# A change to a kernel

A Trainium2 kernel in raw Bass. Each change is traced through the code before it is run; then its result is given, and at the end why.

## The inputs

From the reference program:

~~~python
D_MODEL = 1024
BATCH = 1
SEQ = 1024
DEPTH = 2
DEC_BATCH = 8
DEC_SEQ = 4
PAST_LEN = 2048
PAGE_SIZE = 128
N_A_LAYERS = DEPTH // 2
N_B_LAYERS = DEPTH - N_A_LAYERS
SSM_GROUP = 16
SSM_GROUPS = D_MODEL // SSM_GROUP
SSM_STATE = 64
DT_MIN = 1e-3
DT_MAX = 1e-1
HEAD_DIM = 64
HEADS_PER_BRANCH = D_MODEL // HEAD_DIM
KV_HEADS_PER_BRANCH = 4
Q_PER_KV = HEADS_PER_BRANCH // KV_HEADS_PER_BRANCH
BRANCHES = ((128, 1), (512, 4), (2048, 16))
N_BRANCH = len(BRANCHES)
Q_WIDTH = N_BRANCH * HEADS_PER_BRANCH * HEAD_DIM
KV_WIDTH = N_BRANCH * 2 * KV_HEADS_PER_BRANCH * HEAD_DIM
ATTN_OUT = HEADS_PER_BRANCH * HEAD_DIM
D_FF = 4 * D_MODEL
ROPE_THETA = 10000.0
NORM_EPS = 1e-6
MAX_Q_BLOCK = 128
kernel_name = "yoco_s5_dilated_swa_decode_step"
~~~

The reference program's inputs, by name, type and shape:

~~~text
x_prompt: float32 [1, 1024, 1024]
x_sample: float32 [8, 4, 1024]
cache_kv_w128: float32 [8, 128, 2, 4, 64]
cache_kv_w512: float32 [8, 512, 2, 4, 64]
cache_kv_w2048: float32 [8, 2048, 2, 4, 64]
state_ssm_re: float32 [1, 8, 64, 64]
state_ssm_im: float32 [1, 8, 64, 64]
norm_mix: float32 [2, 1024]
norm_ffn: float32 [2, 1024]
ssm_a_re: float32 [1, 64, 64]
ssm_a_im: float32 [1, 64, 64]
ssm_log_dt: float32 [1, 64]
ssm_b_re: float32 [1, 64, 64, 16]
ssm_b_im: float32 [1, 64, 64, 16]
ssm_c_re: float32 [1, 64, 16, 64]
ssm_c_im: float32 [1, 64, 16, 64]
ssm_d: float32 [1, 1024]
w_glu: float32 [1, 1024, 2048]
kv_norm: float32 [1024]
w_kv: float32 [1024, 1536]
w_q: float32 [1, 1024, 3072]
w_o: float32 [1, 1024, 1024]
w_up: float32 [2, 1024, 4096]
w_down: float32 [2, 4096, 1024]
final_norm: float32 [1024]
~~~

## The kernel

This version passes the check below. Parts that the changes do not touch are left out, as marked.

~~~python
import concourse.bass as bass
from concourse import mybir
from contextlib import ExitStack
F32 = mybir.dt.float32
F32R = mybir.dt.float32r
ACT = mybir.ActivationFunctionType
ALU = mybir.AluOpType
AX = mybir.AxisListType
D = 1024
SEQ = 1024
NS, TS = 8, 4
NSMP = NS * TS
NT = SEQ + NSMP
KT = D // 128
TG, TW = 3, NT // 3
G, PST, GC = 64, 64, 16
NQ = G // 2
L = 8
NCH = SEQ // L
# ... lines 20 to 22 left out
EPS = 1e-6
# ... lines 24 to 26 left out
H_AT = 0
# ... lines 28 to 33 left out
HIDL_AT = HIDH_AT + 4 * NT * 4
RAW_AT = HIDL_AT + 4 * NT * 4
# ... lines 36 to 45 left out
class Chain:
    def __init__(self, eng, sem, n=0):
        self.eng, self.sem, self.n = eng, sem, n
    def __call__(self, ins):
        self.n += 1
        ins.then_inc(self.sem, 1)
# ... lines 52 to 61 left out
        self.ps = ctx.enter_context(nc.psum_tensor("PS", [128, 8, 512], F32))
# ... lines 63 to 80 left out
    def at(self, name, shape, dt, offset):
        return self.nc.alloc_sbuf_tensor_at(name, shape, dt, offset=self.base + offset)
    def dram(self, name, shape):
        return self.nc.dram_tensor(name, shape, F32).ap()
class Ahead:
# ... lines 86 to 89 left out
    def load(self, sp, slot=None):
        for at, dst, src in self.loads:
            if slot is None or at == slot:
                sp.dma_start(dst, src).then_inc(self.w_in[at], 16)
    def hi(self, act, slot=None):
        for s in range(2) if slot is None else (slot,):
            act.wait_ge(self.w_in[s], self.per_slot)
            self.nc.scalar.activation(self.m.wh[:, s, :], self.m.raw[:, s, :], ACT.Copy).then_inc(self.w_hi, 1)
    def lo(self, dve, slot=None):
        for s in range(2) if slot is None else (slot,):
            dve.wait_ge(self.w_hi, s + 1)
            self.nc.vector.tensor_tensor(self.m.wl[:, s, :], self.m.raw[:, s, :], f32(self.m.wh[:, s, :]),
                                         ALU.subtract).then_inc(self.w_lo, 1)
# ... lines 103 to 105 left out
class Norm:
    def __init__(self, nc, m, gain, at, frees=0, sums=0):
# ... lines 108 to 110 left out
        self.x_free, self.x_hi, self.x_lo, self.squared, self.gathered, self.parts, self.summed, self.mean, self.final = m.norm_signals
# ... lines 112 to 116 left out
    def hi(self, act, k):
        scale = 1.0 if self.gain is None else self.m.gain[:, self.gain, k:k + 1]
        self.nc.scalar.activation(self.m.xh[:, k, :], self.m.h[:, k, :], ACT.Copy, scale=scale).then_inc(self.x_hi, 1)
    def lo(self, dve, k):
        m = self.m
        dve.wait_ge(self.x_hi, self.at8 + k + 1)
        if self.gain is None:
            ins = self.nc.vector.tensor_tensor(m.xl[:, k, :], m.h[:, k, :], f32(m.xh[:, k, :]), ALU.subtract)
        else:
            ins = self.nc.vector.scalar_tensor_tensor(out=m.xl[:, k, :], in0=m.h[:, k, :], scalar=m.gain[:, self.gain, k:k + 1],
                                                      in1=f32(m.xh[:, k, :]), op0=ALU.mult, op1=ALU.subtract)
        ins.then_inc(self.x_lo, 1)
# ... lines 129 to 141 left out
    def split_sum(self, dve):
# ... lines 143 to 145 left out
        self.nc.vector.tensor_tensor(self.sqr[:, 1, :], self.sq[:, 1, :], f32(self.sqr[:, 0, :]), ALU.subtract).then_inc(self.parts, 1)
    def sum_up(self, pe, outs):
        pe.wait_ge(self.parts, self.at2 + 2)
        for out, lo in outs:
# ... lines 150 to 152 left out
        mm.then_inc(self.summed, 1)
# ... lines 154 to 177 left out
def mlp_phase(nc, m, block, phase, ahead, norm, free, w_up, w_down, tail):
# ... lines 179 to 181 left out
    sig = Signals(m, phase)
# ... lines 183 to 209 left out
    def _(act):
        def split_hi(c, j):
            act.wait_ge(w_in[j % 2], 16 * (2 * c + j // 2) + 16)
            nc.scalar.activation(m.wh[:, j % 2, :], m.raw[:, j % 2, :], ACT.Copy).then_inc(w_hi, 1)
# ... lines 214 to 232 left out
    def _(dve):
        def split_lo(c, j):
            dve.wait_ge(w_hi, 4 * c + j + 1)
            nc.vector.tensor_tensor(m.wl[:, j % 2, :], m.raw[:, j % 2, :], f32(m.wh[:, j % 2, :]),
                                    ALU.subtract).then_inc(w_lo, 1)
        def mean(part):
            dve.wait_ge(norm.summed, norm.sums + part + 1)
            if part == 0:
                ins = nc.vector.tensor_scalar(m.rs[:, 0:SEQ].rearrange("p (b n) -> p b n", b=2), m.ps[:, 6:8, :], 1.0 / D, EPS,
                                              ALU.mult, ALU.add)
            else:
                ins = nc.vector.tensor_scalar(m.rs[:, SEQ:NT], m.ps[:, 6, 0:NSMP], 1.0 / D, EPS, ALU.mult, ALU.add)
            ins.then_inc(norm.mean, 1)
        norm.split_sum(dve)
        def body(c):
            first = isinstance(c, int) and c == 0
            for j in range(4):
                if j < 2:
                    for i in (2 * j, 2 * j + 1):
# ... lines 252 to 258 left out
                        nc.vector.tensor_tensor(m.hidl[:, i, :], m.tmp[:, 1, :], f32(m.hidh[:, i, :]),
                                                ALU.subtract).then_inc(hid_lo, 1)
# ... lines 261 to 337 left out
    sig = Signals(m, phase)
# ... lines 339 to 341 left out
def mix_product_phase(nc, m, block, phase, w, gated, ahead, norm, w_next, before=None, ready=None):
    NB = KT if gated else KT // 2
    sig = Signals(m, phase)
# ... lines 345 to 373 left out
    def _(act):
        def split_hi(b2, s):
            act.wait_ge(w_in[s], per_load * b2 + per_load)
            nc.scalar.activation(m.wh[:, s, :], m.raw[:, s, :], ACT.Copy).then_inc(w_hi, 1)
# ... lines 378 to 403 left out
    def _(dve):
        def split_lo(n, s):
            dve.wait_ge(w_hi, n + 1)
            nc.vector.tensor_tensor(m.wl[:, s, :], m.raw[:, s, :], f32(m.wh[:, s, :]),
                                    ALU.subtract).then_inc(w_lo, 1)
# ... lines 409 to 496 left out
SEG = 8
NSEG = NCH // SEG
# ... lines 499 to 502 left out
class S5Mem:
    def __init__(self, m):
        at = m.at
# ... lines 506 to 512 left out
        self.urs = at("URS", [NS, (G + 2) * TS * GC], F32, XS_AT)
        self.xs = at("XS", [128, NCH + 1, 2, NQ], F32, XS_AT)
        self.bblk = at("BBLK", [128, NQ, 2, 32], F32, RAW_AT)
        self.ksb = at("KSB", [128, KT, 128], F32, RAW_AT + 8192)
        self.ysr = at("YSR", [128, KT, TS, 32], F32, XR_AT)
        self.stmp = at("STMP", [128, 2, NS, NQ], F32, WT_AT)
        self.u2 = at("U2", [128, G * UC + 24], F32, U2_AT)
        self.sxt = at("SXT", [NS, TS, D], F32, RAW_AT)
        self.cst = at("CST", [128, 2, 8, PST], F32, XS_AT + 16896)
        self.braw = at("BRAW", [128, 2, NQ, GC], F32, XS_AT + 20992)
        self.arow = at("AROW", [NQ, 3, 128], F32, XS_AT + 25088)
        self.dgr = at("DGR", [NQ, 2, 32], F32, XS_AT + 26624)
        self.ldt = at("LDT", [NQ, 2], F32, XS_AT + 26880)
        self.h0r = at("H0R", [128, 2, 2, 128], F32, XS_AT + 27136)
        self.grow = at("GROW", [1, 2, NQ * GC], F32, XS_AT + 29184)
        self.grows = at("GROWS", [48, 128], F32, XS_AT + 33280)
        self.xr = [at("XR", [128, 2, 512], F32, XR_AT), at("XR2", [128, 2, 512], F32, RAW_AT + 12288)]
        self.pt = at("PT", [128, 2, SEG, NQ], F32, XR_AT + 4096)
        self.strow = at("STROW", [128, 6, 128], F32, XR_AT)
        self.gs = at("GS", [128, KT, NSMP], F32, GS_AT)
        self.pw = at("PW", [128, 2, 9, NQ], F32, PW_AT)
        self.cri = at("CRI", [128, 2, NQ, GC], F32, CRI_AT)
        self.lam = at("LAM", [128, 2, 2, NQ], F32, LAM_AT)
# ... lines 536 to 544 stand in the diff
        self.pa = at("PA", [128, 1024], F32, H_AT + 12288)
        self.pb = at("PB", [128, 1024], F32, H_AT + 16384)
        self.bb = at("BB", [128, 2, NQ, GC], F32, H_AT + 20480)
        self.junk = at("JUNK", [128, 2, D], F32, H_AT + 24576)
        self.one = at("ONE", [1, 64], F32, H_AT + 32768)
        self.dgmask = at("DGMASK", [32, GC], F32, H_AT + 33024)
    def xr_of(self, u):
        return self.xr[u % 4 // 2][:, u % 2]
    def states(self, lo):
        return self.xs[:, lo:lo + NCH].rearrange("p (s i) a q -> p s i a q", i=SEG)
# ... lines 555 to 558 left out
def bc(ap, axis, n):
    v = ap.unsqueeze(axis)
    shape = list(v.shape)
    shape[axis] = n
    return v.to_broadcast(shape)
class S5:
    def __init__(self, nc, m, s):
        sig = Signals(m, "s5")
# ... lines 567 to 570 left out
        self.dt_row, self.row_t, self.h_t, self.c_t, self.gb_t, self.step_v, self.act_v, self.c_kept, self.params = (
            sig(n) for n in ("dt_row", "row_t", "h_t", "c_t", "gb_t", "step_v", "act_v", "c_kept", "params"))
        self.sq_smp, self.local, self.carried, self.k_out = (sig(n) for n in ("sq_smp", "local", "carried", "k_out"))
        self.squared, self.rs_step, self.root, self.u_rows, self.u_smp, self.u_zero, self.b_zero = (
            sig(n) for n in ("squared", "rs_step", "root", "u_rows", "u_smp", "u_zero", "b_zero"))
        self.u_turned, self.u_kept, self.s_turned, self.us_kept, self.et_ready, self.et_turned, self.e_kept = (
            sig(n) for n in ("u_turned", "u_kept", "s_turned", "us_kept", "et_ready", "et_turned", "e_kept"))
        self.inc_done, self.inc_kept, self.w_ready, self.t_zero = (sig(n) for n in ("inc_done", "inc_kept", "w_ready", "t_zero"))
        self.xr_in = [sig(f"xr_in{b}") for b in range(4)]
# ... lines 580 to 586 stand in the diff
        pe.wait_ge(self.gelu, 2 * k + 2)
        for t in range(L):
            mm = self.nc.tensor.transpose(self.m.ps[:, 2 * (k % 3) + t // 4, 128 * (t % 4):128 * (t % 4) + 128], self.s.y1[:, k, t, :], self.m.ident[:])
        mm.then_inc(self.y_turned, 1)
def s5_phase(nc, m, block, s, f, a, outs, ahead):
    ps = m.ps
    S = lambda i: s.scr[:, i, :]
    xp = a["x_prompt"][0].rearrange("(p t) d -> p t d", p=128)
    xs_rows = a["x_sample"].rearrange("n t d -> (n t) d")
    UNITS = 2 * (L + 1)
    OWN_KEPT = range(3, KT - 1)
    def unit(u):
        return u % (L + 1), 1 - u // (L + 1)
    def h_rows(u):
        return 128 if unit(u)[0] < L else NSMP
    def set_of(x):
        return slice(TS, TS + L) if x else slice(0, TS)
    def bank4(lo, n):
        return ps[:, lo:lo + n, :].rearrange("p b n -> p (b n)")
    def y_view(k, r):
        return s.y1[:, k].rearrange("p t (x r c) -> p r x t c", r=2, c=GC)[:, r]
    @block.sync
    def _(sp):
        sp.dma_start(m.ident[:], a["c_ident"]).then_inc(f.ident_in, 16)
        for i, n in enumerate(("re", "im")):
            sp.dma_start(s.arow[:, i, :], a["ssm_a_" + n][0].rearrange("(q r) p -> q (r p)", r=2)).then_inc(f.row_in, 16)
        sp.dma_start(s.ldt[:], a["ssm_log_dt"][0].rearrange("(q r) -> q r", r=2)).then_inc(f.row_in, 16)
        for i, n in enumerate(("ssm_d", "norm_mix")):
            sp.dma_start(s.dgr[:, i, :], a[n][0].rearrange("(q x) -> q x", x=32)).then_inc(f.row_in, 16)
        sp.dma_start(s.sxt[:], a["x_sample"]).then_inc(f.smp_in, 16)
        for t in range(L):
            sp.dma_start(s.xt[:, t, :], xp[:, t, :]).then_inc(f.x_in[t // 2], 16)
        sp.wait_ge(f.t_zero, 1)
        sp.wait_ge(f.k_kept, 4)
        tv = s.t[:].rearrange("p (m x r) n -> p m x r n", x=4, r=2)
        for t in range(L):
# ... lines 623 to 630 stand in the diff
            sp.dma_start(outs[8 + i].rearrange("a b (q r) p -> (a b q) (r p)", r=2), s.strow[0:NQ, i, :]).then_inc(f.st_out, 16)
            ov = outs[10 + i].rearrange("a n (q r) p -> (a n q) (r p)", r=2)
            for j in range(2):
                sp.dma_start(ov[128 * j:128 * j + 128, :], s.strow[:, 2 + 2 * i + j, :]).then_inc(f.st_out, 16)
        sp.wait_ge(f.st_out, 96)
    @block.gpsimd
    def _(pool):
        pool.dma_start(s.grow[:], a["norm_mix"][0:1].rearrange("l (q r c) -> l r q c", r=2, c=GC)).then_inc(f.g_in, 16)
        for i, n in enumerate(("re", "im")):
            pool.dma_start(s.braw[:, i], a["ssm_b_" + n][0].rearrange("(q r) p c -> (r p) q c", r=2)).then_inc(f.b_in, 16)
        for i, n in enumerate(("re", "im")):
            pool.dma_start(s.cst[:, i], a["ssm_c_" + n][0].rearrange("(b g) c p -> (g c) b p", g=8)).then_inc(f.c_in, 16)
        for i, n in enumerate(("re", "im")):
            hv = a["state_ssm_" + n][0].rearrange("n (q r) p -> (n q) (r p)", r=2)
            pool.dma_start(s.h0r[:, i], hv.rearrange("(j x) y -> x j y", j=2)).then_inc(f.h_in, 16)
        for i, n in enumerate(("norm_mix", "norm_ffn")):
# ... lines 647 to 649 left out
        step = Chain(pool, f.rs_step)
        for x in range(2):
# ... lines 652 to 654 left out
            else:
                pool.wait_ge(f.squared, L)
# ... lines 657 to 665 left out
        pool.wait_ge(f.u_rows, L)
# ... lines 667 to 669 left out
        def load_x(u):
            t, half = unit(u)
            src = xp[:, t, :] if t < L else xs_rows
            pool.dma_start(s.xr_of(u)[0:h_rows(u), :], src[:, 512 * half:512 * half + 512]).then_inc(f.xr_in[u % 4], 16)
# ... lines 674 to 676 left out
        pool.wait_ge(f.inc_done, NQ)
        nc.gpsimd.memset(s.t[:], 0.0).then_inc(f.t_zero, 1)
        pool.wait_ge(f.t_zero, 1)
        pool.wait_ge(f.inc_kept, NQ // 2)
        lam4 = [bc(s.pw[:, i, 4, :], 1, NS) for i in range(2)]
        for i, op in enumerate((ALU.subtract, ALU.add)):
# ... lines 683 to 685 left out
            ins = nc.gpsimd.tensor_tensor(s.sx[:, i], s.sx[:, i], s.stmp[:, 0], ALU.add)
            if i == 0:
                step(ins)
        ins.then_inc(f.s_state, 1)
        for u in range(4, UNITS):
            pool.wait_ge(f.h_turned, u - 3)
            load_x(u)
    @block.scalar
    def _(act):
# ... lines 695 to 717 left out
        def keep_e(ch):
            act.wait_ge(f.et_turned, ch + 1)
            nc.scalar.activation(s.e[:, 4 * ch:4 * ch + 4].rearrange("p q i s -> p (q i s)"), bank4(6, 2), ACT.Copy).then_inc(f.e_kept, 1)
        def keep_u(b):
            act.wait_ge(f.u_turned, b + 1)
            nc.scalar.activation(s.u2v()[:, 4 * b:4 * b + 4, 0:NCH], ps[:, b % 4, :].rearrange("p (g j) -> p g j", j=NCH),
                                 ACT.Copy).then_inc(f.u_kept, 1)
        def keep_sample():
# ... lines 726 to 730 left out
            nc.scalar.activation(s.u2v()[0:64, G - 1, NCH + NS:UC], ps[0:64, 5, 0:NS], ACT.Copy).then_inc(f.us_kept, 1)
        def keep_increments(p):
# ... lines 733 to 736 left out
            nc.scalar.activation(s.sx[:, :, :, 2 * p:2 * p + 2].rearrange("p i n q -> p n i q"), v[:, NCH:NCH + NS],
                                 ACT.Copy).then_inc(f.inc_kept, 1)
# ... lines 739 to 751 left out
        for r, half in enumerate((slice(0, 64), slice(64, 128))):
            for i in range(2):
                src = ps[half, 2 + 2 * i:4 + 2 * i, :].rearrange("p b (q r c) -> p (b q) r c", r=2, c=GC)[:, :, r, :]
                nc.scalar.activation(s.cri[half, i], src, ACT.Copy, scale=-1.0 if i else 1.0).then_inc(f.c_kept, 1)
        act.wait_ge(f.h_t, 1)
        nc.scalar.activation(s.h0[:].rearrange("p i n q -> p (i n q)"), ps[:, 1, :], ACT.Copy)
        nc.scalar.activation(m.gain[:].rearrange("p a k -> p (a k)")[:, 0:48], ps[:, 7, 0:48], ACT.Copy).then_inc(f.c_kept, 1)
# ... lines 759 to 768 left out
        act.wait_ge(f.u_rows, L)
# ... lines 770 to 773 left out
            if ch == 0:
                keep_sample()
        for p in range(16):
            keep_increments(p)
        for b in range(4):
            act.wait_ge(f.k_done, b + 1)
            nc.scalar.activation(s.ksb[:, 2 * b:2 * b + 2].rearrange("p m n -> p (m n)"),
                                 ps[:, 4 + b % 2, 0:256], ACT.Copy).then_inc(f.k_kept, 1)
# ... lines 782 to 806 stand in the diff
                                 ps[:, 6 + r, :].rearrange("p (k t c) -> p k t c", k=KT, c=GC),
                                 ACT.Gelu_apprx_tanh).then_inc(f.ys_rows, 1)
        act.wait_ge(f.ys_turned, 1)
        nc.scalar.activation(s.gs[:].rearrange("p k (n t) -> p k t n", t=TS),
                             bank4(6, 2).rearrange("p (k t x) -> p k t x", k=KT, t=TS)[:, :, :, 0:NS], ACT.Copy).then_inc(f.ys_kept, 1)
        ahead.hi(act, 0)
        act.wait_ge(f.ys_kept, 1)
        for k in range(KT + 1):
            if k == 6:
                ahead.hi(act, 1)
            if k < KT:
                for r in range(2):
                    if k in OWN_KEPT:
                        act.wait_ge(f.summed, 2 * (k - OWN_KEPT[0]) + r + 1)
                        src = y_view(k, r)
                    else:
                        act.wait_ge(f.y_done, k + 1)
                        src = ps[:, 2 * (k % 3) + r, :].rearrange("p (x t c) -> p x t c", x=4, c=GC)
                    nc.scalar.activation(y_view(k, r), src, ACT.Gelu_apprx_tanh).then_inc(f.gelu, 1)
            if k:
                act.wait_ge(f.y_turned, k)
                nc.scalar.activation(m.xh[:, k - 1, SEQ:NT], s.gs[:, k - 1], ACT.Copy)
                nc.scalar.activation(m.xh[:, k - 1, 0:SEQ], bank4(2 * ((k - 1) % 3), 2), ACT.Copy).then_inc(f.x_hi, 1)
    @block.vector
    def _(dve):
        step = Chain(dve, f.step_v)
# ... lines 833 to 846 left out
        nc.vector.tensor_tensor(s.dgmask[:], m.ident[0:32, 0:GC], m.ident[0:32, GC:2 * GC], ALU.add).then_inc(f.set0, 1)
# ... lines 848 to 855 left out
        for part in PI_PARTS:
# ... lines 857 to 910 left out
        def make_e(ch):
            qs = slice(4 * ch, 4 * ch + 4)
# ... lines 913 to 915 left out
            for i, (x, y, op) in enumerate(((0, 1, ALU.subtract), (1, 0, ALU.add))):
# ... lines 917 to 920 left out
                ins = nc.vector.tensor_tensor(s.et[:, ch % 2, :, i], v(s.pa), v(s.pb), op)
                if i == 0:
                    step(ins)
            ins.then_inc(f.et_ready, 1)
# ... lines 925 to 928 left out
        for r in range(2):
            half = slice(64 * r, 64 * r + 64)
            nc.vector.tensor_copy(s.bblk[half, :, :, 16 * r:16 * r + 16], s.bb[half].rearrange("p i q c -> p q i c")).then_inc(f.params, 1)
        dve.wait_ge(f.c_kept, 5)
        dve.wait_ge(f.u_turned, 16)
        for ch in range(4):
            qs = slice(8 * ch, 8 * ch + 8)
            v = lambda ap: ap[:].rearrange("p (q t c) -> p q t c", q=8, t=L)
            pv = [bc(s.pw[:, i, 1:9, qs].rearrange("p t q -> p q t"), 3, GC) for i in range(2)]
            cr, nci = (bc(s.cri[:, i, qs, :], 2, L) for i in range(2))
            for i, (x, z, op) in enumerate(((cr, nci, ALU.add), (nci, cr, ALU.subtract))):
                nc.vector.tensor_tensor(v(s.pa), pv[0], x, ALU.mult)
                step(nc.vector.tensor_tensor(v(s.pb), pv[1], z, ALU.mult))
                ins = nc.vector.tensor_tensor(s.w[:, qs, i], v(s.pa), v(s.pb), op)
                if i == 0:
                    step(ins)
            ins.then_inc(f.w_ready, 1)
            dve.wait_ge(f.w_ready, ch + 1)
        for i in range(2):
            nc.vector.tensor_copy(s.pt[:, i, 0, :], s.pw[:, i, 8, :])
            nc.vector.tensor_copy(s.lam[:, 0, i], s.pw[:, 0, 8, :])
        nc.vector.tensor_copy(s.lam[:, 1, 0], s.pw[:, 1, 8, :])
        step(nc.vector.tensor_scalar(s.lam[:, 1, 1], s.pw[:, 1, 8, :], -1.0, None, ALU.mult))
# ... lines 952 to 963 stand in the diff
            lam = bc(s.lam[:].rearrange("p b a q -> p b (a q)"), 1, NSEG)
            step(nc.vector.tensor_tensor(tt[:].rearrange("p s b a q -> p s b (a q)"), lam, x, ALU.mult))
            step(nc.vector.tensor_tensor(after[:, :, i], after[:, :, i], tt[:, :, 0], ALU.add))
            ins = nc.vector.tensor_tensor(after[:, :, i], after[:, :, i], tt[:, :, 1, ::-1], ALU.add)
            if i < SEG - 1:
                step(ins)
        ins.then_inc(f.local, 1)
        dve.wait_ge(f.local, 1)
        dve.wait_ge(f.s_state, 1)
        for j in range(SEG, NCH, SEG):
            step(nc.vector.tensor_tensor(s.ct[:], s.lam_seg[:], bc(s.xs[:, j], 1, 2), ALU.mult))
            step(nc.vector.tensor_tensor(s.xs[:, j + SEG], s.xs[:, j + SEG], s.ct[:, 0], ALU.add))
            ins = nc.vector.tensor_tensor(s.xs[:, j + SEG], s.xs[:, j + SEG], s.ct[:, 1, ::-1], ALU.add)
            if j < NCH - SEG:
                step(ins)
        ins.then_inc(f.carried, 1)
        def keep_states():
            dve.wait_ge(f.st_t, 1)
            dve.wait_ge(f.h_kept, UNITS)
            nc.vector.tensor_copy(s.strow[0:NQ, 0:2, :].rearrange("p i n -> p (i n)"), ps[0:NQ, 6, 0:256])
            nc.vector.tensor_copy(s.strow[:, 2:6, :].rearrange("p i n -> p (i n)"), ps[:, 7, :]).then_inc(f.st_kept, 1)
        def low(k):
            dve.wait_ge(f.x_hi, k + 1)
            nc.vector.tensor_tensor(m.xl[:, k, SEQ:NT], s.gs[:, k], f32(m.xh[:, k, SEQ:NT]), ALU.subtract)
            nc.vector.tensor_tensor(m.xl[:, k, 0:SEQ], bank4(2 * (k % 3), 2), f32(m.xh[:, k, 0:SEQ]), ALU.subtract).then_inc(f.x_lo, 1)
            if k == 3:
                ahead.lo(dve, 0)
        def sum_own(k):
            dve.wait_ge(f.y_done, k + 1)
            for r in range(2):
                v = ps[:, 2 * (k % 3) + r, :].rearrange("p (x t c) -> p x t c", x=4, c=GC)
                nc.vector.tensor_tensor(y_view(k, r), v, y_view(k, r), ALU.add).then_inc(f.summed, 1)
# ... lines 996 to 1023 stand in the diff
    @block.tensor
    def _(pe):
        tr = nc.tensor.transpose
        pe.wait_ge(f.ident_in, 16)
        pe.wait_ge(f.dt_row, 1)
        for i in range(3):
            tr(ps[:, 0, 32 * i:32 * i + 32], s.arow[:, i, :], m.ident[0:NQ, 0:NQ])
        tr(ps[0:32, 0, 96:128], s.dgr[:, 0, :], m.ident[0:NQ, 0:NQ]).then_inc(f.row_t, 1)
# ... lines 1032 to 1059 left out
        def turn_u(b):
            if b == 0:
                pe.wait_ge(f.u_rows, L)
# ... lines 1063 to 1097 left out
        pe.wait_ge(f.params, 2)
        for b in range(4):
            pe.wait_ge(f.w_ready, b + 1)
            if b >= 2:
                pe.wait_ge(f.k_kept, b - 1)
            for mq in range(2 * b, 2 * b + 2):
# ... lines 1104 to 1112 left out
                for i in range(2):
                    for x in range(4):
                        q = 4 * mq + x
                        mm = nc.tensor.matmul(out[x][:, GC:128], s.bblk[:, q, i, :], s.w[:, q, i, 0:L - 1, :].rearrange("p t c -> p (t c)"),
                                              start=(i == 0), stop=(i == 1))
            mm.then_inc(f.k_done, 1)
        def sample_out(k, x, r, n):
            return ps[32 * x:32 * x + n, 6 + r, 64 * k:64 * k + 64]
        def turn_x(u):
            n = h_rows(u)
            pe.wait_ge(f.xr_in[u % 4], 16 * (u // 4 + 1))
            if u >= 4:
                pe.wait_ge(f.h_kept, u - 3)
            else:
                pe.wait_ge(f.inc_kept, NQ // 2)
            for k in range(4):
                mm = tr(ps[:, u % 4, 128 * k:128 * k + n], s.xr_of(u)[0:n, 128 * k:128 * k + 128], m.ident[0:n, 0:n])
            mm.then_inc(f.h_turned, 1)
        def take_u(k):
            if k in OWN_KEPT:
                if k - 3 in OWN_KEPT:
                    pe.wait_ge(f.own_kept, 2 * (k - 3 - OWN_KEPT[0]) + 2)
            elif k > 3:
                pe.wait_ge(f.x_lo, k - 2)
            for j in range(8):
                g = 8 * k + j
# ... lines 1139 to 1148 stand in the diff
                for x in range(4):
                    g = 8 * k + 2 * x + r
# ... lines 1151 to 1159 stand in the diff
                    for x in range(4):
                        half, q = slice(64 * r, 64 * r + 64), 4 * k + x
# ... lines 1162 to 1168 stand in the diff
        for k in range(KT):
            for t in range(TS):
                for x in range(4):
                    rows = slice(32 * x, 32 * x + 32)
                    c = 128 * (k % 4) + 32 * t
                    mm = nc.tensor.matmul(ps[rows, 6 + k // 4, c:c + 32], s.ysr[rows, k, t, :], m.ident[rows, rows],
                                          start=True, stop=True)
        mm.then_inc(f.ys_turned, 1)
        pe.wait_ge(f.carried, 1)
        pe.wait_ge(f.s_state, 1)
        pe.wait_ge(f.ys_kept, 1)
        for i in range(2):
            tr(ps[0:NQ, 6, 128 * i:128 * i + 128], s.xs[:, NCH, i, :], m.ident[:])
            for j in range(2):
                mm = tr(ps[:, 7, 128 * (2 * i + j):128 * (2 * i + j) + 128],
# ... lines 1184 to 1190 stand in the diff
                for i in range(2):
                    for r in range(2):
                        half, q = slice(64 * r, 64 * r + 64), 4 * k + x
                        mm = nc.tensor.matmul(ps[:, 2 * (k % 3) + r, 128 * x:128 * x + 128], s.xs[half, 0:NCH, i, q],
                                              s.w[half, q, i].rearrange("p t c -> p (t c)"),
                                              start=(k in OWN_KEPT and x == 0 and i == 0), stop=(x == 3 and i == 1))
            mm.then_inc(f.y_done, 1)
            if k:
                f.turn_y(pe, k - 1)
                if k + 1 < KT and k + 1 not in OWN_KEPT and k + 1 > 2:
# ... lines 1201 to 1207 left out
class AttnMem:
    def __init__(self, m):
        at = m.at
        self.qt = at("QT", [128, 2, 2, SEQ], F32, H_AT)
        self.pts = at("PTS", [128, 2, 4, 256], F32, H_AT + 16384)
# ... lines 1213 to 1231 left out
        self.qs = at("QS", [128, 3, 8, NSMP], F32, TOP_AT + 768)
# ... lines 1233 to 1236 left out
        self.cc = at("CC", [128, 10, NTT, 4], F32, TOP_AT + 9728)
# ... lines 1238 to 1305 left out
class ColTiles:
# ... lines 1307 to 1327 left out
    def hi(self, act, c):
        act.wait_ge(self.w_g, c + 1)
        self.nc.scalar.activation(self.s.wh[:, c % 2], self.s.raw[:, c % 2], ACT.Copy).then_inc(self.w_hi, 1)
    def lo(self, dve, c):
        dve.wait_ge(self.w_hi, c + 1)
        self.nc.vector.tensor_tensor(self.s.wl[:, c % 2], self.s.raw[:, c % 2], f32(self.s.wh[:, c % 2]),
                                     ALU.subtract).then_inc(self.w_lo, 1)
# ... lines 1335 to 1371 left out
class Mixing:
# ... lines 1373 to 1375 left out
        sig = Signals(m, "mi")
# ... lines 1377 to 1379 left out
        self.ex, self.exd, self.step, self.made, self.turned, self.kept = (sig(n) for n in ("ex", "exd", "step", "made", "turned", "kept"))
# ... lines 1381 to 1422 left out
    def part(self, g, b, x):
        return self.s.ml[:, g, 2, :, x, :] if b == 2 else self.s.ml3[:, b, :, x, :]
    def dve_maxima(self, dve, g):
        nc, cc = self.nc, self.s.cc
# ... lines 1427 to 1431 left out
        step = Chain(dve, self.step, 6 * g)
        step(nc.vector.tensor_tensor(cc[:, 0], self.part(g, 0, 0), self.part(g, 1, 0), ALU.min))
        step(nc.vector.tensor_tensor(cc[:, 0], cc[:, 0], self.part(g, 2, 0), ALU.min))
        for b in range(3):
            ins = nc.vector.tensor_tensor(cc[:, 1 + b], cc[:, 0], self.part(g, b, 0), ALU.subtract)
        ins.then_inc(self.ex, 1)
    def act_exp(self, act, g):
        act.wait_ge(self.ex, g + 1)
        self.nc.scalar.activation(self.s.cc[:, 4:7], self.s.cc[:, 1:4], ACT.Exp).then_inc(self.exd, 1)
    def dve_weights(self, dve, g):
        nc, cc = self.nc, self.s.cc
        dve.wait_ge(self.exd, g + 1)
        step = Chain(dve, self.step, 6 * g + 2)
        for b in range(3):
            ins = nc.vector.tensor_tensor(cc[:, 7 + b], cc[:, 4 + b], self.part(g, b, 1), ALU.mult)
# ... lines 1447 to 1452 left out
        for b in range(3):
            ins = nc.vector.tensor_tensor(self.s.cout[:, b].rearrange("p h t -> p t h"), cc[:, 4 + b], cc[:, 7], ALU.mult)
        ins.then_inc(self.made, 1)
# ... lines 1456 to 1458 left out
    def act_keep(self, act, g, src):
        if g:
            act.wait_ge(self.ct_out, 16 * g)
        self.nc.scalar.activation(self.s.ct[:], src, ACT.Copy).then_inc(self.kept, 1)
# ... lines 1463 to 1486 left out
    def act_rows(self, act, g):
# ... lines 1488 to 1490 left out
        self.nc.scalar.activation(self.s.cr[:], self.s.cr_raw[:], ACT.Copy).then_inc(self.row_hi, 1)
    def dve_choice(self, dve):
        nc, s, ident = self.nc, self.s, self.m.ident
        for r in (slice(0, 32), slice(32, 64)):
            c = r.start
            nc.vector.tensor_tensor(s.sel1[r, :], ident[r, c:c + 12], ident[r, c + 12:c + 24], ALU.add).then_inc(self.sel_made, 1)
            ins = nc.vector.tensor_tensor_reduce(out=s.junk[r, :], in0=ident[r, c + 12:c + 24], in1=ident[r, c + 12:c + 24], scale=-1.0,
                                                 scalar=0.0, op0=ALU.mult, op1=ALU.add, accum_out=s.low_rows[r, 0:1])
            ins.then_inc(self.sel_made, 1)
# ... lines 1500 to 1578 left out
        elif x in (14, 15, 19):
            self.dve_weigh(dve, w, (14, 15, 19).index(x))
        elif x in (16, 20):
            self.dve_add(dve, w, (x - 12) // 4)
        elif x in (23, 24, 28):
            self.dve_weigh(dve, w + 1, (23, 24, 28).index(x))
        elif x in (25, 29):
            self.dve_add(dve, w + 1, (x - 21) // 4)
class SampleKeys:
    def __init__(self, nc, m, s):
        sig = Signals(m, "sk")
# ... lines 1590 to 1606 left out
        ps = self.m.ps
# ... lines 1608 to 1622 left out
    def keep_act(self, act, c):
        act.wait_ge(self.turned, c + 1)
        dst, src = self.place(c)
        self.nc.scalar.activation(dst, src, ACT.Copy).then_inc(self.kept[0], 1)
# ... lines 1627 to 1633 left out
    def put_queries(self, dve, pair, kl, r):
# ... lines 1635 to 1637 left out
        for b in range(3):
            for hh in range(2):
                ins = self.nc.vector.tensor_copy(s.qbl[64 * kl:64 * kl + 64, b, pair, :, h0 + 2 * hh].rearrange("p (t n) -> p t n", t=TS),
                                                 s.qs[64 * r:64 * r + 64, b, q0 + hh, :].rearrange("p (n t) -> p t n", t=TS))
        ins.then_inc(self.qb_ready, 1)
def attention_phase(nc, m, block, s, a, outs, w, norm, mlp, mix, keys_s):
    ps = m.ps
# ... lines 1645 to 1655 left out
    sig = Signals(m, "at")
# ... lines 1657 to 1694 left out
    def _(pool):
        def kv_out(n, kind):
# ... lines 1697 to 1700 left out
            if kind == "vt":
                pool.wait_ge(kept, N_IT * n + 7)
                for t in kept_tiles(b):
                    for dst, part in tile_rows(outs[2 + b][0][:, 1].rearrange("t h e -> t (h e)")[:, e], b, t, first):
                        pool.dma_start(dst, s.v[part, n % 3, t, :]).then_inc(v_st, 16)
            elif kind == "kt":
                pool.wait_ge(kept, N_IT * n + 11)
                for i, t in enumerate(kept_tiles(b)):
                    for dst, part in tile_rows(outs[2 + b][0][:, 0].rearrange("t h e -> t (h e)")[:, e], b, t, first):
                        pool.dma_start(dst, s.kout[part, i, :]).then_inc(k_st, 16)
# ... lines 1711 to 1739 left out
    def _(act):
        def keep(i):
# ... lines 1742 to 1744 left out
            if kind == "vt":
# ... lines 1746 to 1748 left out
                nc.scalar.activation(s.v[:, n % 3].rearrange("p t e -> p (t e)"), ps[:, i % 3, :], ACT.Copy).then_inc(kept, 1)
            elif kind == "kt":
# ... lines 1751 to 1753 left out
                nc.scalar.activation(s.kout[:].rearrange("p t e -> p (t e)")[:, 0:w_], ps[:, i % 3, 0:w_], ACT.Copy).then_inc(kept, 1)
            elif kind == "st":
# ... lines 1756 to 1760 left out
                nc.scalar.activation(s.sout[:], ps[0:32, i % 3, 0:64], ACT.Copy).then_inc(kept, 1)
            else:
# ... lines 1763 to 1767 left out
                nc.scalar.activation(s.qa[:, c % 2, lo:lo + k], ps[:, i % 3, 0:k], ACT.Copy).then_inc(kept, 1)
# ... lines 1769 to 1773 left out
        def exps(u):
# ... lines 1775 to 1777 left out
            for r in range(4):
                p = s.ssb[:, u % 2, r, 0:k]
                ins = nc.scalar.activation(p, p, ACT.Exp, scale=0.125, bias=s.ml[:, g, b, t, 0, r:r + 1],
                                           accum_out=s.ml[:, g, b, t, 1, r:r + 1])
            ins.then_inc(expd, 1)
        def keep_p(u):
# ... lines 1784 to 1788 left out
            nc.scalar.activation(s.pts[:, u % 2, 0:2, 0:k], ps[:, 5, :].rearrange("p (r n) -> p r n", r=2)[:, :, 0:k],
                                 ACT.Copy).then_inc(p_kept0, 1)
        def keep_o(u):
# ... lines 1792 to 1794 left out
            nc.scalar.activation(s.ot[:, u % RO].rearrange("p j q -> p (j q)"), ps[:, 7, 0:256], ACT.Copy).then_inc(o_kept, 1)
# ... lines 1796 to 1823 left out
    def _(dve):
# ... lines 1825 to 1835 left out
        def turn_by(c, part):
# ... lines 1837 to 1842 left out
            else:
# ... lines 1844 to 1847 left out
                nc.vector.tensor_tensor(s.qs[:, b, 7], qa[:, SEQ:NT], qb[:, SEQ:NT], ALU.add).then_inc(roped, 1)
# ... lines 1849 to 1860 left out
        def rotate(c):
# ... lines 1862 to 1877 left out
            if kind:
                nc.vector.tensor_tensor(by_tile(s.qt[:, n % 2, kind - 1], b, 1), xa, xb, ALU.add)
                nc.vector.tensor_tensor(s.qs[:, b, 2 * g + kind - 1], qa[:, SEQ:NT], qb[:, SEQ:NT], ALU.add).then_inc(roped, 1)
# ... lines 1881 to 1921 left out
        dve.wait_ge(norm.summed, norm.sums + 1)
# ... lines 1923 to 1954 left out
    def _(pe):
# ... lines 1956 to 1999 left out
        def score(u):
# ... lines 2001 to 2007 left out
            for r in range(4):
                half = slice(64 * (r % 2), 64 * (r % 2) + 64)
# ... lines 2010 to 2060 left out
def sample_phase(nc, m, block, s, a, mix, wo, keys_s):
    ps = m.ps
    sig = Signals(m, "sm")
# ... lines 2064 to 2137 left out
    def _(act):
# ... lines 2139 to 2145 left out
        def keep_o(u):
# ... lines 2147 to 2149 left out
            nc.scalar.activation(s.osb[:, u % 2, :], ps[:, 6 if u < 7 else 3, 0:256], ACT.Copy).then_inc(kept_o, 1)
        act.wait_ge(new_made, 1)
        nc.scalar.activation(s.snt[:, 0:16 * NSMP], ps[0:96, 4, :], ACT.Copy).then_inc(new_kept, 1)
        mix.act_rows(act, 2)
        for u in range(8):
# ... lines 2155 to 2171 left out
            nc.scalar.activation(s.spt[0:96, u % 2, 3, :], ps[0:96, 5, 384:512], ACT.Copy).then_inc(kept_p, 1)
# ... lines 2173 to 2185 left out
        for k in range(KT):
# ... lines 2187 to 2190 left out
            nc.scalar.activation(m.xl[:, k, 0:SEQ], result(k), ACT.Copy).then_inc(x_hi, 1)
# ... lines 2192 to 2194 left out
        nc.scalar.activation(m.xl[:, :, SEQ:NT], s.at_s[:], ACT.Copy).then_inc(s_hi, 1)
        wo.hi(act, 1)
    @block.vector
    def _(dve):
        dve.wait_ge(s.scores, N_STEPS)
        dve.wait_ge(s.pv, N_STEPS)
        def place(u):
            g, t = u // 4, u % 4
            dve.wait_ge(picked, u + 1)
            for e in range(2):
                src = ps[64 * e:64 * e + 64, 6:8, :].rearrange("p b c -> p (b c)")[:, 256:528].rearrange("p (j c) -> p j c", j=2)
                src = src[:, :, 0:128].rearrange("p j (n h r) -> p r j n h", n=4, r=2)[:, :, :, :, 2 * e:2 * e + 2]
                for r in range(2):
                    dst = s.at_s[64 * r:64 * r + 64].rearrange("p (j e k) (n t) -> p e t j n k", j=2, e=2, t=TS)
                    ins = nc.vector.tensor_copy(dst[:, e, t, :, 4 * g:4 * g + 4, :], src[:, r])
            ins.then_inc(placed, 1)
        def low(k):
            dve.wait_ge(x_hi, k + 1)
            nc.vector.tensor_tensor(m.xh[:, k, 0:SEQ], result(k), f32(m.xl[:, k, 0:SEQ]), ALU.subtract).then_inc(x_lo, 1)
# ... lines 2214 to 2267 left out
        nc.vector.tensor_tensor(m.xh[:, :, SEQ:NT], s.at_s[:], f32(m.xl[:, :, SEQ:NT]), ALU.subtract).then_inc(s_lo, 1)
# ... lines 2269 to 2380 left out
def final_phase(nc, m, block, outs, tail):
    ps, norm, yf = m.ps, tail.norm, tail.yf
    sig = Signals(m, "fin")
# ... lines 2384 to 2415 left out
    def _(act):
# ... lines 2417 to 2421 left out
        for t in range(9):
            n = rows(t)
            act.wait_ge(turned, t + 1)
            nc.scalar.activation(yr[0:n, t, 0:512], ps[0:n, 2 * (t % 3), :], ACT.Copy, scale=fs[0:n, 5, t:t + 1]).then_inc(kept0, 1)
    @block.vector
    def _(dve):
        step = Chain(dve, f_step)
# ... lines 2429 to 2457 left out
        s5, at = S5Mem(m), AttnMem(m)
# ... lines 2459 to 2523 left out
~~~

## The check

Each version is built for the chip and then run in the instruction-level simulator with its race detector on. The run must end, and the outputs must be finite and agree with the reference within bounds. A version can fail by a data race, a semaphore race, a deadlock, NaN or inf, wrong values, a read of memory that it has not written, or a refusal by the build. The simulator fills memory that was never written with NaN and refuses most reads of bytes that still belong to an earlier tile.

## Change 1, to the kernel above

~~~diff
--- before.py
+++ after.py
@@ -536,9 +536,9 @@
         self.sx = at("SX", [128, 2, NS, NQ], F32, SX_AT)
         self.rsq = at("RSQ", [128, 4, TS + L], F32, RSQ_AT)
         self.lam_seg = at("LAM_SEG", [128, 2, 2, NQ], F32, SMALL_AT + 1312)
-        self.xtmp = at("XTMP", [128, NSEG, 2, 2, NQ], F32, H_AT + 4096)
+        self.xtmp = at("XTMP", [128, NSEG, 2, 2, NQ], F32, RAW_AT)
         self.ct = at("CT", [128, 2, 2, NQ], F32, WT_AT)
-        self.cc = [at(f"C{i}", [128, NSEG - 1, SEG // 2, NQ // 2], F32, RAW_AT + 8192 + 4096 * i) for i in range(2)]
+        self.cc = [at(f"C{i}", [128, NSEG - 1, SEG - 1, NQ // 4], F32, RAW_AT + 8192 + 4096 * i) for i in range(2)]
         self.h0 = at("H0", [128, 2, NS, NQ], F32, SMALL_AT + 1824)
         self.scr = at("SCR", [128, 32, NQ], F32, H_AT)
         self.et = at("ET", [128, 2, 4, 2, L, GC], F32, H_AT + 4096)
@@ -580,7 +580,7 @@
         self.h_turned, self.h_kept, self.k_done, self.k_kept = (sig(n) for n in ("h_turned", "h_kept", "k_done", "k_kept"))
         self.ys_done, self.ys_rows, self.ys_turned, self.ys_kept, self.s_state = (
             sig(n) for n in ("ys_done", "ys_rows", "ys_turned", "ys_kept", "s_state"))
-        self.own_done, self.own_kept, self.summed = sig("own_done"), sig("own_kept"), sig("summed")
+        self.own_done, self.own_kept, self.summed, self.tables = sig("own_done"), sig("own_kept"), sig("summed"), sig("tables")
         self.scanned, self.st_t, self.st_kept, self.st_out, self.y_done, self.gelu, self.y_turned, self.x_hi, self.x_lo = (
             sig(n) for n in ("scanned", "st_t", "st_kept", "st_out", "y_done", "gelu", "y_turned", "x_hi", "x_lo"))
     def turn_y(self, pe, k):
@@ -623,8 +623,9 @@
             for x in range(4):
                 sp.dma_start(tv[GC * t:GC * t + GC, :, x, 0, GC * t:128],
                              s.ksb[32 * x:32 * x + 16, :, 0:128 - GC * t]).then_inc(f.k_out, 16)
+        sp.wait_ge(f.local, 1)
         ahead.load(sp, 0)
-        sp.wait_ge(f.scanned, 2)
+        sp.wait_ge(f.scanned, 4)
         ahead.load(sp, 1)
         sp.wait_ge(f.st_kept, 1)
         for i in range(2):
@@ -782,25 +783,30 @@
         act.wait_ge(f.t_zero, 1)
         act.wait_ge(f.k_kept, 4)
         tv = s.t[:].rearrange("p (m x r) n -> p m x r n", x=4, r=2)
+        def keep_h(u):
+            t, half = unit(u)
+            if u == 0:
+                act.wait_ge(f.params, 2)
+                act.wait_ge(f.w_ready, 4)
+            if u == UNITS // 2:
+                act.wait_ge(f.tables, 1)
+            act.wait_ge(f.h_turned, u + 1)
+            n = h_rows(u)
+            nc.scalar.activation(m.h[:, 4 * half:4 * half + 4, 128 * t:128 * t + n],
+                                 ps[:, u % 4, :].rearrange("p (k c) -> p k c", k=4)[:, :, 0:n], ACT.Copy).then_inc(f.h_kept, 1)
         for t in range(L):
             for x in range(4):
                 act.dma_start(tv[GC * t:GC * t + GC, :, x, 1, GC * t:128],
                               s.ksb[32 * x + 16:32 * x + 32, :, 0:128 - GC * t]).then_inc(f.k_out, 16)
-        act.wait_ge(f.params, 2)
-        act.wait_ge(f.w_ready, 4)
-        for u in range(UNITS):
-            t, half = unit(u)
-            if u == UNITS // 2:
-                for k in OWN_KEPT:
-                    act.wait_ge(f.own_done, k - OWN_KEPT[0] + 1)
-                    for r in range(2):
-                        nc.scalar.activation(y_view(k, r), ps[:, 2 * (k % 3) + r, :].rearrange("p (x t c) -> p x t c", x=4, c=GC),
-                                             ACT.Copy).then_inc(f.own_kept, 1)
-                act.wait_ge(f.local, 1)
-            act.wait_ge(f.h_turned, u + 1)
-            n = h_rows(u)
-            nc.scalar.activation(m.h[:, 4 * half:4 * half + 4, 128 * t:128 * t + n],
-                                 ps[:, u % 4, :].rearrange("p (k c) -> p k c", k=4)[:, :, 0:n], ACT.Copy).then_inc(f.h_kept, 1)
+            for u in range(2 * t, 2 * t + 2):
+                keep_h(u)
+        for u in range(2 * L, UNITS):
+            keep_h(u)
+        for k in OWN_KEPT:
+            act.wait_ge(f.own_done, k - OWN_KEPT[0] + 1)
+            for r in range(2):
+                nc.scalar.activation(y_view(k, r), ps[:, 2 * (k % 3) + r, :].rearrange("p (x t c) -> p x t c", x=4, c=GC),
+                                     ACT.Copy).then_inc(f.own_kept, 1)
         act.wait_ge(f.ys_done, 1)
         for r in range(2):
             nc.scalar.activation(s.ysr[:, :, :, GC * r:GC * r + GC],
@@ -952,12 +958,13 @@
         for n in (1, 2, 4):
             powers(s.pt, 0, n)
         for i in range(2):
-            nc.vector.tensor_copy(s.lam_seg[:, 0, i], s.pt[:, 0, SEG - 1, :])
+            nc.vector.tensor_copy(s.lam_seg[:, 0, i], s.pt[:, 0, SEG - 1, :]).then_inc(f.tables, 1)
         nc.vector.tensor_copy(s.lam_seg[:, 1, 0], s.pt[:, 1, SEG - 1, :])
         step(nc.vector.tensor_scalar(s.lam_seg[:, 1, 1], s.pt[:, 1, SEG - 1, :], -1.0, None, ALU.mult))
         dve.wait_ge(f.s_turned, 1)
         step(nc.vector.memset(s.xs[:, 0], 0.0))
         dve.wait_ge(f.inc_kept, NQ // 2)
+        dve.wait_ge(f.k_done, 4)
         after, tt = s.states(1), s.xtmp
         for i in range(1, SEG):
             x = bc(after[:, :, i - 1].rearrange("p s a q -> p s (a q)"), 2, 2)
@@ -996,28 +1003,32 @@
         dve.wait_ge(f.carried, 1)
         dve.wait_ge(f.k_out, 1024)
         dve.wait_ge(f.h_turned, UNITS)
-        for half in range(2):
-            qs = slice(NQ // 2 * half, NQ // 2 * half + NQ // 2)
-            for part, (lo, n) in enumerate(((0, SEG // 2), (SEG // 2, SEG // 2 - 1))):
-                c0, c1 = (s.cc[j][:, :, 0:n] for j in range(2))
-                carry = [bc(s.states(0)[:, 1:NSEG, 0, j, qs], 2, n) for j in range(2)]
-                pw = [bc(s.pt[:, j, lo:lo + n, qs], 1, NSEG - 1) for j in range(2)]
-                for j, op in enumerate((ALU.subtract, ALU.add)):
-                    x = after[:, 1:NSEG, lo:lo + n, j, qs]
-                    nc.vector.tensor_tensor(c0, carry[0], pw[j], ALU.mult)
-                    step(nc.vector.tensor_tensor(c1, carry[1], pw[1 - j], ALU.mult))
-                    step(nc.vector.tensor_tensor(x, x, c0, ALU.add))
-                    ins = nc.vector.tensor_tensor(x, x, c1, op)
-                    if part and j:
-                        ins.then_inc(f.scanned, 1)
-                        dve.wait_ge(f.scanned, half + 1)
-                    else:
-                        step(ins)
-                    if half and not part and not j:
-                        keep_states()
-                    if half and part and not j:
-                        low(0)
-        for k in range(1, KT):
+        n = SEG - 1
+        for part in range(4):
+            qs = slice(NQ // 4 * part, NQ // 4 * part + NQ // 4)
+            carry = [bc(s.states(0)[:, 1:NSEG, 0, j, qs], 2, n) for j in range(2)]
+            pw = [bc(s.pt[:, j, 0:n, qs], 1, NSEG - 1) for j in range(2)]
+            for j, op in enumerate((ALU.subtract, ALU.add)):
+                x = after[:, 1:NSEG, 0:n, j, qs]
+                nc.vector.tensor_tensor(s.cc[0][:], carry[0], pw[j], ALU.mult)
+                step(nc.vector.tensor_tensor(s.cc[1][:], carry[1], pw[1 - j], ALU.mult))
+                step(nc.vector.tensor_tensor(x, x, s.cc[0][:], ALU.add))
+                ins = nc.vector.tensor_tensor(x, x, s.cc[1][:], op)
+                if j:
+                    ins.then_inc(f.scanned, 1)
+                    dve.wait_ge(f.scanned, part + 1)
+                else:
+                    step(ins)
+                if (part, j) == (1, 0):
+                    keep_states()
+                elif (part, j) == (2, 0):
+                    low(0)
+                elif (part, j) == (2, 1):
+                    low(1)
+                elif (part, j) == (3, 0):
+                    sum_own(3)
+                    low(2)
+        for k in range(3, KT):
             if k + 1 in OWN_KEPT:
                 sum_own(k + 1)
             low(k)
@@ -1139,10 +1150,10 @@
                 mm = nc.tensor.matmul(ps[:, 2 * (k % 3) + j % 2, 128 * (j // 2):128 * (j // 2) + 128], s.u2_of(g, 0, NCH), s.t[:, g, :],
                                       start=(j < 2), stop=(k in OWN_KEPT and j >= 6))
             return mm
-        for u in range(UNITS // 2):
+        for u in range(UNITS):
             turn_x(u)
         pe.wait_ge(f.k_out, 1024)
-        pe.wait_ge(f.h_kept, UNITS // 2)
+        pe.wait_ge(f.h_kept, UNITS)
         pe.wait_ge(f.k_kept, 4)
         for k in range(KT):
             for r in range(2):
@@ -1151,9 +1162,6 @@
                     nc.tensor.matmul(sample_out(k, x, r, 32), s.u2_of(g, NCH + NS, 32), s.t[:, g, 0:64], start=(k == 0), stop=False)
         for k in OWN_KEPT:
             take_u(k).then_inc(f.own_done, 1)
-        pe.wait_ge(f.own_kept, 2 * len(OWN_KEPT))
-        for u in range(UNITS // 2, UNITS):
-            turn_x(u)
         for k in range(KT):
             for i in range(2):
                 for r in range(2):
@@ -1162,7 +1170,7 @@
                         mm = nc.tensor.matmul(sample_out(k, x, r, NS), s.h0[half, i, :, q], s.w[half, q, i, 0:TS, :].rearrange("p t c -> p (t c)"),
                                          start=False, stop=(k == KT - 1 and i == 1))
         mm.then_inc(f.ys_done, 1)
-        pe.wait_ge(f.h_kept, UNITS)
+        pe.wait_ge(f.own_kept, 2 * len(OWN_KEPT))
         for k in range(3):
             take_u(k)
         pe.wait_ge(f.ys_rows, 2)
@@ -1184,7 +1192,7 @@
                         s.sx[:, i, 4 * j:4 * j + 4, :].rearrange("p n q -> p (n q)"), m.ident[:])
         mm.then_inc(f.st_t, 1)
         for k in range(KT):
-            pe.wait_ge(f.scanned, k // 4 + 1)
+            pe.wait_ge(f.scanned, k // 2 + 1)
             if k in OWN_KEPT:
                 pe.wait_ge(f.x_lo, k - 2)
             for x in range(4):
~~~

### Trace

1. Hunks in order.
 - 536: `xtmp` moves from `H_AT + 4096` to `RAW_AT`; `cc` becomes [15, 7, 8].
 - 580: new semaphore `tables`.
 - 623: SP waits `local` before `ahead.load(sp, 0)` and `scanned` 4 before slot 1.
 - 782: ACT interleaves `keep_h(u)` with its `k_out` DMAs; the `own_kept` copies follow all 18 units; half 0 waits `tables` instead of `local`.
 - 952: `tables` rises on the `lam_seg` copies; DVE waits `k_done` 4 before using `xtmp`.
 - 996: the scan runs as four q-quarters; `keep_states`, `low` and `sum_own` are placed between them.
 - 1139 to 1162: PE turns all 18 units first; the waits on `h_kept` and `own_kept` move.
 - 1184: the PE wait becomes `scanned` `k // 2 + 1`.

2. `xtmp` bytes. 16·2·2·32·4 = 8192, so it fills RAW 0..8191, exactly `bblk` (32·2·32·4 = 8192). Could DVE overwrite `bblk` while PE reads it? Its printed reads are the matmuls before `mm.then_inc(f.k_done, 1)`, and `dve.wait_ge(f.k_done, 4)` precedes the first `tt` write. `ksb` starts at 8192, outside. Another overlap is raw slot 0, whose load now waits `local`, raised by the last reader of `tt`.

3. `cc` bytes. 15·7·8·4 = 3360, under the 4096 spacing. `cc[0]` lies on `ksb`, whose readers are the 64 DMAs counted by `k_out` 1024 = 64·16. `cc[1]` lies on XR2, read by `turn_x` and covered by `h_turned` 18. DVE waits for both before the scan. Slot 1 is loaded after `scanned` 4, the last `cc` use.

4. Half 0 of `m.h`. A k row is 1056·4 = 4224 bytes, so half 0 covers H 0..16895: `scr`, `et`, `pa` and 512 bytes of `pb`. UNITS is 18, and units 9..17 are half 0. Removing `local` matters only for DVE accesses after `tables`. The old `xtmp` at H 4096..12287 was one; it has moved out. The remaining DVE code uses, among others, `lam`, `lam_seg`, `pt`, `xs`, `ct` and `cc`, none in that range. `et` was consumed before `keep_e`, earlier on ACT itself. `pa` and `pb` serve `w`, each pass ending at `dve.wait_ge(f.w_ready, ch + 1)`.

5. Could `powers(s.pt, ...)` still use scratch there? Its body is left out. The `tables` increment sits on a copy that reads `pt[:, 0, 7]`, after all three calls on a strict FIFO engine. `tables` gets two increments and the wait is for 1: both come from DVE in order, and the first already follows the calls.

6. Half 1 (H 16896..33791) keeps its former guards: `params` 2 and `w_ready` 4 at `u == 0`.

7. Is there a cycle through the interleaving? ACT at t=0 waits `h_turned` 1 and 2. PE `turn_x(0)` needs `xr_in` and `inc_kept`, and stands before the `k_out` wait. At u=4 PE waits `h_kept` 1, and the pool loads unit 4 after `h_turned` 1. Unit 9, at t=4, needs `tables`, which DVE reaches after `w_ready` without needing `k_out`. Units 16 and 17 follow the DMA loop. PE then sees `k_out` 1024 and `h_kept` 18. No cycle.

8. PSUM after the turns. `turn_x` uses banks 0..3, all copied out at `h_kept` 18; banks 4 and 5 are covered by `k_kept` 4. `take_u` for 3, 4, 5, 6 uses pairs 0/1, 2/3, 4/5, 0/1; k=6 waits `own_kept` 2, which ACT supplies after `own_done` 1. `take_u(0..2)` follows `own_kept` 8. The old second `h_kept` wait is subsumed by the earlier one. `ys_done` follows `take_u(6)` on PE with no wait between, and ACT reaches it after its own copies.

9. `XR` reuse: `ysr` at XR_AT is written after `ys_done`, later on PE than every `turn_x`. `pt` at XR_AT + 4096 is beyond the 4096-byte XR.

10. Scan operands. Carry [15, 8] is broadcast on axis 2 to [15, 7, 8]; `pt` [7, 8] is broadcast on axis 1 to the same; x is `after[:, 1:16, 0:7, j, qs]`. Rows are xs[8s+1..8s+7], the same as the old 4+3 split. Carry rows xs[8s] are not in x. Part p finishes q 8p..8p+7; PE's k reads q 4k..4k+3, hence part k//2. k=0 needs `scanned` 1, k=7 needs 4. The j=1 increment follows a stepped j=0.

11. `keep_states` at part 1, j=0 needs `st_t`. PE reaches that through `carried`, `s_state` and `ys_kept`, all before its `scanned` wait. ACT's `ahead.hi(act, 0)` needs the slot 0 load, which needs `local`: already raised.

12. `low(0)` at part 2 needs `x_hi` 1: PE `turn_y(0)` follows k=1, which needs `scanned` 1; available is 2. `low(1)` after part 2 needs `turn_y(1)` after k=2, `scanned` 2; available is 3.

13. `sum_own(3)` at part 3, j=0 needs `y_done` 4: `scanned` 2 and `x_lo` 1, both met. `low(2)` needs `x_hi` 3: ACT's k=3 gelus need `summed` 2, just given, then `y_turned` 3 from `turn_y(2)` with `gelu` 6. Nothing there needs `scanned` 4. Afterwards `sum_own(4)` needs `scanned` 3 and `x_lo` 2; `sum_own(6)` needs `scanned` 4 and `x_lo` 4, given by `low(3)`. `range(3, KT)` misses no k: 0, 1, 2 are done inside.

14. Banks there: PE k=3 rewrites banks 0/1 after `x_lo` 1, and k=4 rewrites 2/3 after `x_lo` 2. `low` reads after `x_hi`, raised by ACT's copy. `sum_own(3)` finishes before the gelus that release `turn_y(3)`.

15. `xl[1]` and `xl[2]` are now written before the last quarter ends. The addresses of `xl` are left out. `xl[0]` was already written mid-scan, and PE still reads `xs` and `w` after later `xl` rows, so nothing printed shows a clash.

16. The riskiest access is half 0 of `m.h` over the old scratch, closed by the `xtmp` move and `act.wait_ge(f.tables, 1)`. Unseen bodies and addresses leave some doubt. The forecast is a pass.

Verdict before the run: it passes the check (chance of passing: 83 in 100).

### Result

The version passed the check.

## Why change 1 passed

A near version deadlocked:

~~~text
DeadlockException: Deadlock detected!
simulate(): machine quiescent with 41 timeline(s) still parked — deadlock:
  core 0 I-1149: parked on SemWait { wait: SyncWait { sync_type: semaphore, id: 172, ant_name: Some("s5_x_hi"), wait_mode: sem_ge_imm, wait_value: Some(3), wait_reg: None }, receive_overhead_ns: 7 }
  core 0 I-232: parked on SemWait { wait: SyncWait { sync_type: semaphore, id: 165, ant_name: Some("s5_scanned"), wait_mode: sem_ge_imm, wait_value: Some(4), wait_reg: None }, receive_overhead_ns: 0 }
[cut]
~~~

From that version to this one:

~~~diff
--- before.py
+++ after.py
@@ -1027,6 +1027,6 @@
                     low(1)
                 elif (part, j) == (3, 0):
+                    sum_own(3)
                     low(2)
-                    sum_own(3)
         for k in range(3, KT):
             if k + 1 in OWN_KEPT:
~~~

The easiest place to break is the tail of the quartered scan, where DVE both feeds ACT and waits for it. ACT raises `x_hi` for row 2 in its loop trip k = 3. That trip first runs the gelus of k = 3, and since 3 is in `OWN_KEPT` they stand behind `act.wait_ge(f.summed, 2 * (k - OWN_KEPT[0]) + r + 1)`, values 1 and 2. Only DVE raises `summed`, in `sum_own(3)`. So `sum_own(3)` must precede `low(2)`, which waits `x_hi` 3. The passing version has that order.

The near version differs only there: `low(2)` comes first. The message shows `s5_x_hi` with value 3, which is `low(2)`. ACT, likely among the cut lines, waits for `summed` 1, which DVE would raise next. `scanned` stands at 3, because part 3's j = 1 is never reached. The parked `s5_scanned` wait for 4 is therefore a consequence, likely `sp.wait_ge(f.scanned, 4)`: by the printed lines PE stops earlier, in `turn_y(3)` on `gelu` 8.

The rule comes from the code's own waits and increments; the message confirms it. `sum_own(3)` itself can run: `y_done` 4 needs `scanned` 2 and `x_lo` 1, both already met.

The trace in hindsight. The forecast was right. Step 13 decided it: it places the k = 3 gelus, `summed` 2 "just given" and `x_hi` 3 in the right order, and the near version's deadlock is that order reversed. The recount agrees: `scanned` is 3 at that point, PE's k = 3 needs 2, and `sum_own(6)` needs `scanned` 4 and `x_lo` 4. 

Step 16 called the half 0 writes of `m.h` the riskiest access; the passing run exercised it without a fault, but no failing run shown isolates it. Step 4 rested on base addresses that are left out, step 5 on the unseen body of `powers`, and step 15 on the unseen place of `xl`. The pass settles these doubts for the simulator only; a chip run is not run.

To carry over. When work of another stage is woven into a loop on one engine, check for each inserted wait whether the engine that answers it first needs an increment that the waiting engine issues later in its own order.
